# A change to a kernel

A Trainium2 kernel in raw Bass. Each change is traced through the code before it is run; then its result is given, and at the end why.

## The inputs

From the reference program:

~~~python
D_MODEL = 1024
BATCH = 1
SEQ = 256
DEPTH = 2
CHUNK = 64
HEAD_DIM = 64
RWKV_HEADS = 8
SB_HEADS = 8
RWKV_W = RWKV_HEADS * HEAD_DIM
SB_W = SB_HEADS * HEAD_DIM
D_MIX = RWKV_W + SB_W
DECAY_RANK = 32
ICLR_RANK = 32
VRES_RANK = 32
GATE_RANK = 96
D_FF = 3584
N_EXPERTS = 8
TOP_K = 2
SB_BLOCK = 128
NORM_EPS = 1e-6
LNX_EPS = 64e-5
DECAY_SCALE = math.exp(-0.5)
kernel_name = 'hybrid_rwkv7_stickbreaking_moe_block'
_drawn_inputs = setup_inputs
def setup_inputs(seed: int = 0) -> dict:
    key = jax.random.key(seed)
    ks = jax.random.split(key, DEPTH + 1)
    params = {'x': jax.random.normal(ks[0], (BATCH, SEQ, D_MODEL), jnp.float32)}
    for l in range(DEPTH):
        params.update(_init_layer(ks[l + 1], l))
    return params
def setup_inputs(seed=0):
    import zlib
    import numpy as np
    out = dict(_drawn_inputs(seed))
    spreads = {}
    factors = {}
    for name, (base, spread) in spreads.items():
        noise = np.random.default_rng([zlib.crc32(name.encode()), seed]).standard_normal(out[name].shape)
        drawn = base * np.exp(spread * noise) if base else spread * noise
        out[name] = __import__('jax').numpy.asarray(drawn.astype(out[name].dtype))
    for name, factor in factors.items():
        out[name] = (out[name] * factor).astype(out[name].dtype)
    return out
~~~

## The kernel

This version passes the check below. Parts that the changes do not touch are left out, as marked.

~~~python
import math
from contextlib import ExitStack
import numpy as np
import concourse.bass as bass
import concourse.mybir as mybir
F32, F32R, I32 = mybir.dt.float32, mybir.dt.float32r, mybir.dt.int32
ALU, ACT, AX = mybir.AluOpType, mybir.ActivationFunctionType, mybir.AxisListType
P = 128
TOK, D, F = 256, 1024, 3584
TT = TOK // P
KD = D // P
HD = 64
# ... lines 13 to 23 left out
FT = 256
# ... lines 25 to 43 left out
sq_done ms_done rstd_done xn_ready xT_mm xT_act xT_dve
mw_loaded0 mw_loaded1 mw_loaded2 mw_loaded3 wo_loaded w_hi w_lo proj_mm shift_act shifted sb_copied lw_ready
# ... lines 46 to 60 left out
dve_step act_step pool_step""".split()
class Stream:
    def __init__(self, s, part, token_tiles, slot0, credit):
        self.T, self.slot0, self.credit = token_tiles, slot0, credit
# ... lines 65 to 77 left out
def build(nc, a, out):
    with ExitStack() as ctx:
        s = {n: ctx.enter_context(nc.semaphore(n)) for n in SIGNALS}
        mw_loaded = [s[f"mw_loaded{i}"] for i in range(4)]
        bank = [ctx.enter_context(nc.psum_tensor(f"bank{i}", [P, 512], F32)) for i in range(8)]
# ... lines 83 to 101 left out
        xT_hi, = place(at, ("xT_hi", [KD, TOK], F32R))
        at = top[0]
        xT_lo, = place(at, ("xT_lo", [KD, TOK], F32R))
# ... lines 105 to 135 left out
        xg_hi, xg_small, y_small = place(starts["xT_hi"], ("xg_hi", [KD, BIG], F32R),
# ... lines 137 to 163 left out
        w_lo, = place(starts["raw_gu"], ("w_lo", [2, KD, 2 * FT], F32R))
# ... lines 165 to 205 left out
        def post_tmp(m, t, half):
            return scr[:, t, half] if m == 2 else xn_half(t, half)
        ff = Stream(s, "ff_", 2, 1, 0)
        def each_pair(eng, step):
            step(0, False, True)
            eng.wait_ge(s["table_ready"], 2)
            last_pair = eng.value_load(table[0:1, LAST_AT:LAST_AT + 1], min_val=NE // 2 - 1,
                                       max_val=MAX_PAIRS - 1)
            with eng.Fori(1, last_pair) as i:
                step(i, False, False)
            step(last_pair, True, False)
            return last_pair
        FIRST_BIG_BANKS = (3, 4)
        def first_big(j):
            return bank[FIRST_BIG_BANKS[j]][:, 0:4 * BIG].rearrange("p (k n) -> p k n", n=BIG)
        SCATTER_BANKS, LAST_BANKS, LAST_SEL_BANK = (2, 7, 3, 4), (2, 0, 3, 4), 1
        def merge_no(l, level, r):
            return (l * (LEVELS - 1) + level - 1) * 2 + r
        halves = [slice(i * HD, (i + 1) * HD) for i in range(2)]
        def chunk(c):
            return slice(c * HD, (c + 1) * HD)
        def head(h):
            return slice(h * HD, (h + 1) * HD)
        def pair_of_heads(g):
            return slice(g * P, (g + 1) * P)
        Y_BANKS, G_BANKS, AT_BANKS, BK_BANKS = (2, 0), (3, 1), (4, 0), (4, 5, 4)
        def squares(of, r):
            return of[:, r].rearrange("p h q n -> p (h q) n")
        def direct(r):
            return ddT[:, r, 0].rearrange("p h q n -> p (h q) n")[:, :, 0:HB]
        def turned(r):
            return ddT[:, r, 0].rearrange("p h q n -> p (h q) n")[:, :, HB:HD]
        def whole(r):
            return ddT[:, r, 1].rearrange("p h q n -> p (h q) n")
        def level_no(l, level, r):
            return (l * (LEVELS - 2) + level - 1) * 2 + r
        def turned_no(l, level, r):
            return (l * (LEVELS - 1) + level) * 2 + r
        def compact(b):
# ... lines 245 to 251 stand in the diff
        block = ctx.enter_context(nc.Block())
        PIECES = 13
        PRODUCED = (2, 4, 6, 8, 10, 12, 14, 16, 18, 20, 22, 23, 25)
        PROJ = PRODUCED[-1]
        def piece_width(l, p):
            return width(l) - 3 * RW if p == 6 else FT
        def piece_at(l, p):
            return p * FT if p <= 6 else width(l) + (p - 7) * FT
        def piece_slot(l, p):
            return (p + 2 * l) % 4
        def piece_load(l, p):
            return sum(piece_slot(m, q) == piece_slot(l, p) for m in range(l + 1) for q in range(PIECES)
                       if (m, q) <= (l, p))
        def piece_used(eng, l, p):
            eng.wait_ge(s["proj_mm"], PROJ * l + PRODUCED[p])
        def in_raw(of, l, p):
# ... lines 268 to 274 stand in the diff
        def load_rows(eng, l):
            eng.wait_ge(s["prepared"], l + 1)
            nl = width(l) - 3 * RW - LO_WA
            def row(name, count, ap):
                eng.dma_start(rows[l][ROW[name]:ROW[name] + count], ap).then_inc(s["params_loaded"], 16)
            row("mu", 12, L("mu", l)[0:3 * RW].rearrange("(r p) -> r p", p=P))
            eng.dma_start(rows[l][12:13, 0:LO_WA], L("mu", l)[3 * RW:3 * RW + LO_WA].unsqueeze(0)
                          ).then_inc(s["params_loaded"], 16)
            eng.dma_start(rows[l][13:14, 0:nl], L("mu", l)[3 * RW + LO_WA:width(l)].unsqueeze(0)
                          ).then_inc(s["params_loaded"], 16)
            for name in ("decay0", "iclr0", "k_k", "k_a", "lnx_g", "lnx_b", "sb_g") + ("vres0",) * l:
                row(name, G, L(name, l).rearrange("(r p) -> r p", p=P))
            row("r_k", G, L("r_k", l).rearrange("(r q) p -> r (q p)", q=2))
            row("mix_pre", KD, L("mix_pre", l).rearrange("(r p) -> r p", p=P))
            row("ffn_pre", KD, L("ffn_pre", l).rearrange("(r p) -> r p", p=P))
        @block.sync
        def _(sp):
            sp.dma_start(x[:], a["x"][0].rearrange("(t p) d -> p t d", p=P)).then_inc(s["x_loaded"], 16)
            def mixer_loads(l):
                for p in range(PIECES):
                    if p >= 4:
                        piece_used(sp, l, p - 4)
                    elif l == 1:
                        sp.wait_ge(s["ff_gu_lo"], 2 * (NF - 1 + p // 2))
                    src = L("w_in", l)[:, piece_at(l, p):piece_at(l, p) + piece_width(l, p)]
                    sp.dma_start(in_raw(raw_gu, l, p), src.rearrange("(k p) n -> p k n", p=P)
                                 ).then_inc(mw_loaded[piece_slot(l, p)], 16)
                    if l == 0 and p == 3:
                        sp.wait_ge(s["params_loaded"], 16 * 13)
                        load_rows(sp, 1)
                for half in range(2):
                    piece_used(sp, l, 11 + half)
                    sp.dma_start(raw_gu[:, (9 * l + 7 + half) % 2],
                                 L("w_out", l)[:, half * RW:(half + 1) * RW].rearrange("(k p) n -> p k n", p=P)
                                 ).then_inc(s["wo_loaded"], 16)
            def load_gu(q, slot, wg, wu, f):
                for n, w in enumerate((wg, wu)):
                    sp.dma_start(raw_gu[:, slot, :, n * FT:(n + 1) * FT],
                                 w.rearrange("(k p) n -> p k n", p=P)[:, :, bass.ds(f * FT, FT)]
                                 ).then_inc(q.gu_loaded[slot], 16)
# ... lines 315 to 318 left out
            def slot_ff(f):
                return (f + ff.slot0) % 2
            dense = [L("ff_gate", 0), L("ff_up", 0), L("ff_down", 0)]
            for f in range(2):
                out_half_used(sp, 0, f)
                load_gu(ff, slot_ff(f), dense[0], dense[1], f)
            sp.wait_ge(s["yT_done"], NC)
            load_d(ff, slot_ff(0), dense[2], 0)
            for f in range(2, 4):
                sp.wait_ge(s["ff_gu_lo"], 2 * (f - 1))
                load_gu(ff, slot_ff(f), dense[0], dense[1], f)
                if f > 2:
                    sp.wait_ge(s["ff_d_lo"], f - 2)
                load_d(ff, slot_ff(f - 1), dense[2], f - 1)
            with sp.Fori(2, NF // 2) as j:
                for v in range(2):
                    sp.wait_ge(s["ff_gu_lo"], 4 * j + 2 * v - 2)
                    load_gu(ff, slot_ff(v), dense[0], dense[1], 2 * j + v)
                    sp.wait_ge(s["ff_d_lo"], 2 * j + v - 2)
                    load_d(ff, slot_ff(v + 1), dense[2], 2 * j + v - 1)
            sp.wait_ge(s["ff_d_lo"], NF - 2)
            load_d(ff, slot_ff(NF - 1), dense[2], NF - 1)
            mixer_loads(1)
            out_half_used(sp, 1, 0)
            def load_columns(name, slot, w, u):
# ... lines 344 to 346 left out
                else:
                    for piece in range(2):
                        k = slice(piece * KD // 2, (piece + 1) * KD // 2)
# ... lines 350 to 415 left out
        def _(pool):
# ... lines 417 to 474 left out
            def zero_squares(l):
                nc.gpsimd.memset(keys0[:], 0.0).then_inc(s["squares_zero"], 1)
                pool.wait_ge(s["proj_mm"], PROJ * (l + 1))
# ... lines 478 to 505 left out
        def _(act):
# ... lines 507 to 531 left out
            def norm(n):
                l, gain = n // 2, ROW["ffn_pre" if n % 2 else "mix_pre"]
                for k in range(KD):
# ... lines 535 to 538 left out
                    dst = xT_hi[:, k] if n < 3 else xnT[:, k]
                    nc.scalar.activation(dst, src, ACT.Copy, scale=cols[l][:, gain + k:gain + k + 1]
                                         ).then_inc(s["xT_act"], 1)
            def high_parts(n, t):
                l, gain = n // 2, ROW["ffn_pre" if n % 2 else "mix_pre"]
                for k in range(KD):
                    act.wait_ge(s["xT_mm"], 4 * n + 2 * t + k // 4 + 1)
                    nc.scalar.activation(xT_hi[:, k, t * P:(t + 1) * P], turned_rows(t, k), ACT.Copy,
                                         scale=cols[l][:, gain + k:gain + k + 1]).then_inc(s["xT_act"], 1)
            def split_w(l, p):
                act.wait_ge(mw_loaded[piece_slot(l, p)], 16 * piece_load(l, p))
# ... lines 550 to 553 left out
                nc.scalar.copy(in_hi(l, p), in_raw(raw_gu, l, p)).then_inc(s["w_hi"], 1)
            def mixer(l):
                def block_bank(b, m=P, n=TOK):
                    return bank[4 + b % 4][0:m, 0:n]
                def shift(b):
                    act.wait_ge(s["proj_mm"], PROJ * l + b + 1)
# ... lines 560 to 563 left out
                def copy(b):
                    act.wait_ge(s["proj_mm"], PROJ * l + b + 1 + b // 22)
# ... lines 566 to 631 left out
                def sb_out(p):
                    act.wait_ge(s["o_mm"], l * G + p + 1)
                    for hh, rows_ in enumerate(halves):
                        nc.scalar.copy(yo[rows_, G + p], bank[6 + hh][rows_, 0:TOK]).then_inc(s["o_copied"], 1)
# ... lines 636 to 639 left out
                def keys_copied(r, hh):
# ... lines 641 to 643 left out
                    for i, rows_ in enumerate(quarters):
                        nc.scalar.copy(keys[r][rows_, hh, :, quarters[i % 2]], got[rows_, :, 0:HB])
# ... lines 646 to 655 left out
                def w_copy(c):
                    act.wait_ge(s["w_mm"], NC * l + c + 1)
                    rows_ = halves[c % 2]
                    nc.scalar.copy(wsb[rows_], bank[4 + c // 2][rows_]).then_inc(s["w_copied"], 1)
                def u_copy(c):
                    act.wait_ge(s["u_mm"], NC * l + c + 1)
                    rows_ = halves[c % 2]
                    nc.scalar.copy(uv[rows_, c], bank[0][rows_]).then_inc(s["u_copied"], 1)
# ... lines 664 to 667 left out
                def tok_copies(pair):
                    act.wait_ge(s["tok_mm"], 2 * l + pair + 1)
                    for c in (2 * pair, 2 * pair + 1):
                        rows_ = halves[1 - c % 2]
                        nc.scalar.copy(uv[rows_, c], bank[2 + pair][rows_]).then_inc(s["tok_ready"], 1)
# ... lines 673 to 749 left out
            def mixer_to_dense():
# ... lines 751 to 754 left out
                split_gu(ff, ff.slot0, 0, 1, first=True, pieces=(0,))
                norm_tile(1, 1)
                split_gu(ff, ff.slot0, 0, 1, first=True, pieces=(1,))
# ... lines 758 to 771 left out
            def split_gu(q, slot, tile, load, first=False, pieces=(0, 1)):
                act.wait_ge(q.gu_loaded[slot], load * 32)
                if not first:
                    act.wait_ge(q.gu_mm, tile * q.T - q.T)
                for piece in pieces:
                    k = slice(piece * KD // 2, (piece + 1) * KD // 2)
                    nc.scalar.copy(gu_hi[:, slot, k], raw_gu[:, slot, k]).then_inc(q.gu_hi, 1)
# ... lines 779 to 790 left out
            def tiles(q, f0, load0, u0, local, next_split=True):
                for w in range(2):
                    slot, nxt = (w + q.slot0) % 2, (w + 1 + q.slot0) % 2
                    if next_split or w == 0:
                        split_gu(q, nxt, f0 + w + 1, load0 + 1 + w, first=local + w == 0)
                    for t in range(q.T):
# ... lines 797 to 799 left out
                        if not (local == 0 and w == 0 and t == 0):
                            hT_of(q, u - 1, 1 - v)
                        if t == 0 and w and not next_split:
                            split_d(q, slot, f0 + w, load0 + 1, first=local + w < 2)
                    if next_split or not w:
                        split_d(q, slot, f0 + w, load0 + 1, first=local + w < 2)
# ... lines 806 to 814 left out
            tiles(ff, 0, 0, 0, 0)
            with act.Fori(1, NF // 2 - 1) as j:
                tiles(ff, 2 * j, j, 4 * j, 2)
            tiles(ff, NF - 2, NF // 2 - 1, 2 * NF - 4, 2, next_split=False)
            hT_of(ff, 2 * NF - 1, 1)
# ... lines 820 to 824 left out
            def split_gate(b):
                for piece in range(2):
                    act.wait_ge(s["big_gate_loaded" + "01"[piece]], b * 16 + 16)
                    k = slice(piece * KD // 2, (piece + 1) * KD // 2)
                    nc.scalar.copy(gate_hi[:, k], big_gate[:, k]).then_inc(s["big_gate_hi"], 1)
            def split_up(b):
                for piece in range(2):
                    act.wait_ge(s["big_up_loaded" + "01"[piece]], b * 16 + 16)
                    k = slice(piece * KD // 2, (piece + 1) * KD // 2)
                    nc.scalar.copy(up_hi[:, k], big_up[:, k]).then_inc(s["big_up_hi"], 1)
            def split_down(b):
                act.wait_ge(s["big_down_loaded"], b * 16 + 16)
                for piece in range(2):
                    c = slice(2 * piece, 2 * piece + 2)
                    nc.scalar.copy(down_hi[:, c], big_down[:, c]).then_inc(s["big_down_hi"], 1)
            def gathered(n, j):
                act.wait_ge(s["gather_mm"], n * 3 + j + 1)
                ks = slice(3 * j, min(3 * j + 3, KD))
# ... lines 843 to 914 left out
        def _(dve):
# ... lines 916 to 937 left out
            def norm(n):
                l, gain = n // 2, ROW["ffn_pre" if n % 2 else "mix_pre"]
                for k in range(KD):
# ... lines 941 to 945 left out
                    if n == 0:
                        dve.wait_ge(s["xT_act"], 2 * (k // 2) + 2)
                        STT(xT_lo[:, k], src, col, xT_hi[:, k].bitcast(F32), ALU.mult, ALU.subtract
                            ).then_inc(s["xT_dve"], 1)
                    else:
                        TSop(xnT[:, k], src, col, None, ALU.mult).then_inc(s["xT_dve"], 1)
            def low_parts(n, t):
                l, gain = n // 2, ROW["ffn_pre" if n % 2 else "mix_pre"]
                for k in range(KD):
                    rows_ = slice(t * P, (t + 1) * P)
                    dve.wait_ge(s["xT_act"], XT_DONE[n] + KD * t + 4 * (k // 4) + 4)
                    STT(xT_lo[:, k, rows_], turned_rows(t, k), cols[l][:, gain + k:gain + k + 1],
                        xT_hi[:, k, rows_].bitcast(F32), ALU.mult, ALU.subtract).then_inc(s["xT_dve"], 1)
            def split_w(l, p):
                dve.wait_ge(s["w_hi"], PIECES * l + p + 1)
                TTop(in_raw(w_lo, l, p), in_raw(raw_gu, l, p), in_hi(l, p).bitcast(F32), ALU.subtract
                     ).then_inc(s["w_lo"], 1)
# ... lines 963 to 1136 left out
                for k in range(G):
                    dve.wait_ge(s["rs_done"], 4 * l + k // 2 + 1)
                    STT(yo[:, G + k], yo[:, G + k], col("sb_g", k), sq_sb[:, k * TOK:(k + 1) * TOK], ALU.mult,
                        ALU.mult).then_inc(s["mixed"], 1)
                for i in range(2):
                    dve.wait_ge(s["mean_mm"], 2 * l + i + 1)
                    y2 = yo[:, 2 * i:2 * i + 2]
                    TTop(y2, y2, bank[i][:].rearrange("p (g n) -> p g n", g=2), ALU.subtract
                         ).then_inc(s["centred"], 1)
                dve.wait_ge(s["centred"], 2 * l + 2)
                for k in range(G):
                    dve.wait_ge(s["rs_done"], 4 * l + k // 2 + 3)
                    link(TTop(yo[:, k], yo[:, k], sq_rw[:, k * TOK:(k + 1) * TOK], ALU.mult))
                    link(TSop(yo[:, k], yo[:, k], col("lnx_g", k), col("lnx_b", k), ALU.mult, ALU.add))
                    link(TTop(yo[:, k], yo[:, k], rkv[:, k], ALU.add))
                    TTop(yo[:, k], yo[:, k], gate[:, k], ALU.mult).then_inc(s["mixed"], 1)
            def vscr(g):
                return ddT[:].rearrange("p r k h q n -> p (r k h q n)")[:, g * TOK:(g + 1) * TOK]
            def post_mean(m, t):
                dve.wait_ge(s["post_sq"], 4 * m + 2 * t + 2)
                link(TTop(ms[:, t:t + 1], pss[:, t, 0:1], pss[:, t, 1:2], ALU.add))
                TSop(ms[:, t:t + 1], ms[:, t:t + 1], 1.0 / D, NORM_EPS, ALU.mult, ALU.add
                     ).then_inc(s["post_ms"], 1)
            def post_scale(m, t):
                dve.wait_ge(s["post_rstd"], 2 * m + t + 1)
                dve.wait_ge(s["post_loaded"], 16 * (m + 1))
                for half in range(2):
                    last = STT(post_tmp(m, t, half), post_src(m, t, half), rstd[:, t:t + 1],
                               gpost[:, half * 512:(half + 1) * 512], ALU.mult, ALU.mult)
                link(last)
            def post_add(m, t):
                for half in range(2):
                    last = TTop(x_half(t, half), x_half(t, half), post_tmp(m, t, half), ALU.add)
                last.then_inc(s["x_ready"], 1)
            def post_tile(m, t):
                post_mean(m, t)
                post_scale(m, t)
                post_add(m, t)
            def mixer_to_dense():
                post_tile(0, 0)
# ... lines 1177 to 1185 stand in the diff
                post_mean(1, 0)
                post_scale(1, 0)
                post_mean(1, 1)
                post_add(1, 0)
                post_scale(1, 1)
                norm_mean(2, 0)
                post_add(1, 1)
                norm_scale(2, 0)
                norm_tile(2, 1)
                for t in range(TT):
                    low_parts(2, t)
            def post_then_norm(m):
                for t in range(TT):
                    post_tile(m, t)
                    norm_tile(m + 1, t)
                norm(m + 1)
            def split_gu(q, slot, tile, load, first=False, pieces=(0, 1)):
                for piece in pieces:
                    dve.wait_ge(q.gu_hi, 2 * tile + piece + 1)
                    k = slice(piece * KD // 2, (piece + 1) * KD // 2)
                    TTop(gu_lo[:, slot, k], raw_gu[:, slot, k], gu_hi[:, slot, k].bitcast(F32), ALU.subtract
                         ).then_inc(q.gu_lo, 1)
            def split_d(q, slot, tile, load, first=False):
                dve.wait_ge(q.d_hi, tile + 1)
                TTop(d_lo[:, slot], raw_d[:, slot], d_hi[:, slot].bitcast(F32), ALU.subtract
                     ).then_inc(q.d_lo, 1)
            def h_of(q, u, v):
                dve.wait_ge(q.silu, u + 1)
                TTop(h[:, v], silu[:, v], bank[v][:, FT:2 * FT], ALU.mult).then_inc(q.h_done, 1)
            def hT_of(q, u, v):
                dve.wait_ge(q.hT_hi, u + 1)
                TTop(hT_lo[:, v], bank[2 + v][:, 0:2 * P].rearrange("p (c n) -> p c n", n=P),
                     hT_hi[:, v].bitcast(F32), ALU.subtract).then_inc(q.hT_lo, 1)
            def tiles(q, f0, load0, u0, local, next_split=True):
                for w in range(2):
                    slot, nxt = (w + q.slot0) % 2, (w + 1 + q.slot0) % 2
                    if next_split or w == 0:
                        split_gu(q, nxt, f0 + w + 1, None)
                    for t in range(q.T):
                        v = (w * q.T + t) % 2
                        u = u0 + w * q.T + t
                        h_of(q, u, v)
                        if not (local == 0 and w == 0 and t == 0):
                            hT_of(q, u - 1, 1 - v)
                        if t == 0 and w and not next_split:
                            split_d(q, slot, f0 + w, None)
                    if next_split or not w:
                        split_d(q, slot, f0 + w, None)
# ... lines 1234 to 1240 left out
            for rows_ in halves:
                nc.vector.tensor_copy(score_mask[rows_], up_mask[rows_, :, rows_])
            nc.vector.tensor_reduce(eps[:, 2:4], ident[:].rearrange("p (h a n) -> p a h n", a=2, n=HB), AX.XY, ALU.add)
            link(nc.vector.memset(level_mask[:], 0.0))
            for i, rows_ in enumerate(quarters):
                nc.vector.tensor_copy(first_mask[rows_], wide_masks[rows_, 0, rows_])
                nc.vector.tensor_copy(level_mask[rows_, :, i % 2], wide_masks[rows_, 1:LEVELS - 1, rows_])
                last = nc.vector.tensor_copy(ident2[rows_], ident[rows_, rows_])
# ... lines 1249 to 1253 left out
            tiles(ff, 0, 0, 0, 0)
            with dve.Fori(1, NF // 2 - 1) as j:
                tiles(ff, 2 * j, j, 4 * j, 2)
            tiles(ff, NF - 2, None, 2 * NF - 4, 2, next_split=False)
            hT_of(ff, 2 * NF - 1, 1)
# ... lines 1259 to 1266 left out
            def split_gate(b):
                for piece in range(2):
                    dve.wait_ge(s["big_gate_hi"], b * 2 + piece + 1)
                    k = slice(piece * KD // 2, (piece + 1) * KD // 2)
                    TTop(gate_lo[:, k], big_gate[:, k], gate_hi[:, k].bitcast(F32), ALU.subtract
                         ).then_inc(s["big_gate_lo"], 1)
            def split_up(b):
                for piece in range(2):
                    dve.wait_ge(s["big_up_hi"], b * 2 + piece + 1)
                    k = slice(piece * KD // 2, (piece + 1) * KD // 2)
                    TTop(up_lo[:, k], big_up[:, k], up_hi[:, k].bitcast(F32), ALU.subtract
                         ).then_inc(s["big_up_lo"], 1)
            def split_down(b, pieces=(0, 1)):
                for piece in pieces:
                    dve.wait_ge(s["big_down_hi"], b * 2 + piece + 1)
                    c = slice(2 * piece, 2 * piece + 2)
# ... lines 1283 to 1386 left out
            def select(n):
                for t in range(TT):
                    for at, width_ in ((n, slice(0, BIG)), (n + SMALL_AT, slice(BIG, SEL))):
# ... lines 1390 to 1402 left out
            def gathered(n, j):
                dve.wait_ge(s["xg_small"], n * 3 + j + 1)
                ks = slice(3 * j, min(3 * j + 3, KD))
# ... lines 1406 to 1451 left out
        @block.tensor
        def _(pe):
            mm = nc.tensor.matmul
            def columns(l):
                pe.wait_ge(s["params_loaded"], 16 * (13 + 14 * l))
                nc.tensor.transpose(bank[6 * (1 - l)][:, 0:NROWS], rows[l][0:NROWS, :], ident[0:NROWS, 0:NROWS]
                                    ).then_inc(s["cols_mm"], 1)
            def norm(n):
                for t in range(TT):
                    if n == 0 and t:
                        columns(0)
                    elif t:
                        keep_busy(bank[7], NORM_BUSY[0])
                    pe.wait_ge(s["xn_ready"], 2 * n + t + 1)
                    for k in range(KD):
                        at_c = (k % 2) * TOK + t * P
                        last = nc.tensor.transpose(bank[k // 2][:, at_c:at_c + P],
                                                   xn[:, t, k * P:(k + 1) * P], ident[:])
                        if t and k % 2:
                            last.then_inc(s["xT_mm"], 1)
                if n:
                    keep_busy(bank[7], NORM_BUSY[1])
            def turn_tile(n, t):
                pe.wait_ge(s["xn_ready"], 2 * n + t + 1)
                for k in range(KD):
                    last = nc.tensor.transpose(turned_rows(t, k), xn[:, t, k * P:(k + 1) * P], ident[:])
                    if k % 4 == 3:
                        last.then_inc(s["xT_mm"], 1)
            def mixer(l):
                W = lambda half: raw_gu[:, (9 * l + 7 + half) % 2]
                def split(p):
                    pe.wait_ge(s["w_lo"], PIECES * l + p + 1)
                def project(b, p, c0, m):
                    if l == 0 and b == 2:
                        pe.wait_ge(s["cols_ready"], 1)
                    if b >= 4:
                        if b - 4 < 14:
                            pe.wait_ge(s["shifted"], 14 * l + b - 3)
                        else:
# ... lines 1491 to 1498 stand in the diff
                    last.then_inc(s["proj_mm"], 1)
                    return last
                def project_piece(p, b):
# ... lines 1502 to 1528 stand in the diff
                project(12, 6, 0, LO_WA)
                project(13, 6, LO_WA, low_m(l, 13))
                project_piece(7, 14)
                pe.wait_ge(s["ups_loaded"], [48, 112][l])
                pe.wait_ge(s["lw_ready"], 2 * l + 1)
                for g in range(G):
                    ch = slice(g * P, (g + 1) * P)
                    mm(bank[g][:, 0:TOK], up_dec[0:LO_WA, ch], lw[0:LO_WA, 0], start=True, stop=True)
                    mm(bank[g][:, TOK:2 * TOK], up_icl[0:LO_WA, ch], lw[0:LO_WA, 0], start=True, stop=True
                       ).then_inc(s["upA_mm"], 1)
                project_piece(8, 16)
                pe.wait_ge(s["lw_ready"], 2 * l + 2)
                mg = low_m(l, 13)
                for g in range(G):
                    pe.wait_ge(s["dec_done"], l * G + g + 1)
                    ch = slice(g * P, (g + 1) * P)
                    last = mm(bank[g][:, 0:TOK], up_gate[0:mg, ch], lw[0:mg, 1], start=True, stop=True)
                    if l:
                        last = mm(bank[g][:, TOK:2 * TOK], up_vres[0:mg, ch], lw[0:mg, 1], start=True,
                                  stop=True)
                    last.then_inc(s["upB_mm"], 1)
                split(9)
                project(18, 9, 0, P)
                pe.wait_ge(s["kksq_done"], l + 1)
                pe.wait_ge(s["gate_done"], (l + 1) * G)
                for i in range(2):
                    last = mm(bank[i][:], heads1[:], rn[:, 2 * i:2 * i + 2], start=True, stop=True)
                last.then_inc(s["kkn_mm"], 1)
                project(19, 9, P, P)
                project_piece(10, 20)
                def project_sbv(p):
                    split(p)
                    hi, lo = in_hi(l, p), in_raw(w_lo, l, p)
                    for t in range(TT):
                        pe.wait_ge(s["sb_copied"], 10 * l + 5 + t)
                        tok, o = slice(t * P, (t + 1) * P), bank[6 + t][:, (p - 11) * FT:(p - 10) * FT]
                        for k in range(KD):
                            mm(o, xT_hi[:, k, tok], hi[:, k], start=k == 0, stop=False, skip_group_check=True)
                            mm(o, xT_hi[:, k, tok], lo[:, k], start=False, stop=False, skip_group_check=True)
                            last = mm(o, xT_lo[:, k, tok], hi[:, k], start=False, stop=k == KD - 1,
                                      skip_group_check=True)
                        if p > 11 or t:
                            last.then_inc(s["proj_mm"], 1)
# ... lines 1572 to 1655 left out
                def at_block(hh, q):
                    return slice((4 * hh + q) * HB, (4 * hh + q + 1) * HB)
# ... lines 1658 to 1667 left out
                def y_corner(r):
                    pe.wait_ge(s["dd_ready"], turned_no(l, LEVELS - 2, r) + 1)
                    for hh, q in blocks:
                        for i in range(2):
                            rows_ = quarters[2 * i]
                            last = mm(bank[Y_BANKS[r]][quarters[2 * i + 1], at_block(hh, q)], corner[rows_, r, hh, q, 0:HB],
                                      ddT[rows_, r, 0, hh, q, 0:HB], start=True, stop=True, skip_group_check=True)
# ... lines 1675 to 1691 left out
                def corner_products(r):
                    pe.wait_ge(s["ddT_ready"], turned_no(l, LEVELS - 2, r) + 1)
                    pe.wait_ge(s["y_copied"], merge_no(l, LEVELS - 1, r) + 1)
                    for hh, q in blocks:
                        for i in range(2):
                            rows_ = quarters[2 * i + 1]
                            last = mm(bank[G_BANKS[r]][quarters[2 * i], at_block(hh, q)], ysb[rows_, r, hh, q, 0:HB],
                                      ddT[rows_, r, 0, hh, q, HB:HD], start=True, stop=True, skip_group_check=True)
# ... lines 1700 to 1727 left out
                def u_products(c):
                    pe.wait_ge(s["w_copied"], NC * l + c + 1)
                    rows_ = halves[c % 2]
                    for h in range(2 * G):
                        r, hh, q = h // 4, h % 2, 2 * (h // 2 % 2) + c // 2
                        last = mm(bank[0][rows_, head(h)], ddT[rows_, r, 1, hh, q], wsb[rows_, head(h)], start=True,
# ... lines 1734 to 1809 left out
                u_products(2)
                old_state(2)
                sb_o(3)
                y_out(1)
                y_from_state(2)
                state_products(2)
                pe.wait_ge(s["sq2_done"], 2 * l + 1)
                head_means(sq_sb, 6)
                w_state(3)
                u_products(3)
                y_out(2)
                y_from_state(3)
                y_out(3)
                def project_out(t, half, ks, first=False, final=False):
                    for n, k in enumerate(ks):
                        pe.wait_ge(s["mixed"], l * KD + (k - G if k >= G else k + G) + 1)
                        last = mm(post_src(2 * l, t, half), yo[:, k, t * P:(t + 1) * P],
                                  W(half)[:, k], start=first and n == 0, stop=final and n == len(ks) - 1)
                    if final:
                        last.then_inc(s["wo_mm"], 1)
                recurrent, attended = range(G), range(G, KD)
                pe.wait_ge(s["wo_loaded"], 32 * (l + 1))
                project_out(0, 0, attended, first=True)
                pe.wait_ge(s["yT_done"], (l + 1) * NC)
                for i in range(2):
                    mm(bank[i][:], heads64[:], yo[:, 2 * i:2 * i + 2], start=True, stop=True
                       ).then_inc(s["mean_mm"], 1)
                project_out(0, 1, attended[:-1], first=True)
                pe.wait_ge(s["sq2_done"], 2 * l + 2)
                head_means(sq_rw, 2)
                project_out(0, 1, attended[-1:])
                project_out(1, 0, attended, first=True)
                project_out(0, 0, recurrent, final=True)
                project_out(0, 1, recurrent, final=True)
                project_out(1, 1, attended, first=True)
                project_out(1, 0, recurrent, final=True)
                if l == 0:
                    turn_tile(1, 0)
                project_out(1, 1, recurrent, final=True)
            def first_products(q):
                pe.wait_ge(s["xT_dve"], XT_DONE[1] + KD)
                keep_busy(bank[7], DENSE_BUSY)
# ... lines 1852 to 1860 stand in the diff
                    last = mm(bank[0][:], xT_hi[:, k, 0:P], gu_lo[:, q.slot0, k], start=False, stop=k == KD - 1)
                last.then_inc(q.gu_mm, 1)
                pe.wait_ge(s["xT_dve"], XT_DONE[1] + 2 * KD)
            def gu_products(q, u, v, slot, wait_split, tile, wait_bank):
                if wait_split:
                    pe.wait_ge(q.gu_lo, 2 * tile + 1)
                if wait_bank:
                    pe.wait_ge(q.h_done, u - 1)
                t = v
                for k in range(KD):
                    if wait_split and k == KD // 2:
                        pe.wait_ge(q.gu_lo, 2 * tile + 2)
                    hi = xT_hi[:, k, t * P:(t + 1) * P]
                    lo = xT_lo[:, k, t * P:(t + 1) * P]
                    mm(bank[v][:], hi, gu_hi[:, slot, k], start=k == 0, stop=False)
                    mm(bank[v][:], hi, gu_lo[:, slot, k], start=False, stop=False)
                    last = mm(bank[v][:], lo, gu_hi[:, slot, k], start=False, stop=k == KD - 1)
                last.then_inc(q.gu_mm, 1)
            def transposes(q, u, v):
                pe.wait_ge(q.h_done, u + 1)
                for c in range(2):
                    last = nc.tensor.transpose(bank[2 + v][:, c * P:(c + 1) * P], h[:, v, c * P:(c + 1) * P],
                                               ident[:])
                last.then_inc(q.tr_mm, 1)
            def down_products(q, u, v, slot, tile, wait_split, first, final):
                pe.wait_ge(q.hT_lo, u + 1)
                if wait_split:
                    pe.wait_ge(q.d_lo, tile + 1 + q.credit)
                y0 = 4 + 2 * (v if q.T == 2 else 0)
                for half in range(2):
                    cl = slice(half * 512, (half + 1) * 512)
                    for c in range(2):
                        o = bank[y0 + half][:]
                        st, fi = first and c == 0, final and c == 1
                        mm(o, hT_hi[:, v, c], d_hi[:, slot, c, cl], start=st, stop=False)
                        mm(o, hT_hi[:, v, c], d_lo[:, slot, c, cl], start=False, stop=False)
                        last = mm(o, hT_lo[:, v, c], d_hi[:, slot, c, cl], start=False, stop=fi)
                last.then_inc(q.dn_mm, 1)
            def tiles(q, f0, load0, u0, local, next_split=True):
                for w in range(2):
                    slot = (w + q.slot0) % 2
                    for t in range(q.T):
                        i = w * q.T + t
                        v, u, ul = i % 2, u0 + i, local * q.T + i
                        if local or w or t:
                            gu_products(q, u, v, slot, t == 0, f0 + w, ul >= 2)
                        else:
                            first_products(q)
                        if ul >= 1:
                            if ul >= 3:
                                pe.wait_ge(q.hT_lo, u - 1)
                            transposes(q, u - 1, 1 - v)
                        if ul >= 2:
                            back = 2 // q.T
                            down_products(q, u - 2, v, (w - back + q.slot0) % 2, f0 + w - back, t == 0,
                                          ul - 2 < q.T, False)
            def tiles_end(q, u_end, f_end):
                pe.wait_ge(q.hT_lo, u_end - 1)
                transposes(q, u_end - 1, 1)
                slot_last = (NF - 1 + q.slot0) % 2
                slot_prev = slot_last if q.T == 2 else 1 - slot_last
                down_products(q, u_end - 2, 0, slot_prev, f_end - 2 // q.T, True, False, True if q.T == 2
                              else False)
                down_products(q, u_end - 1, 1, slot_last, f_end - 1, q.T == 1, False, True)
            def keep_busy(at, products):
                for _ in range(products):
                    mm(at[:, 0:P], ident[:], ident[:], start=True, stop=True, skip_group_check=True)
            pe.wait_ge(s["prepared"], 3)
            norm(0)
            mixer(0)
            tiles(ff, 0, 0, 0, 0)
            with pe.Fori(1, NF // 2 - 1) as j:
# ... lines 1933 to 1940 stand in the diff
            pe.wait_ge(s["xT_dve"], XT_DONE[3] + 4)
            pe.wait_ge(s["router_loaded"], 16)
            for t in range(TT):
                for k in range(KD):
                    last = mm(bank[6][:, t * NE:(t + 1) * NE], xnT[:, k, t * P:(t + 1) * P], router[:, k],
                              start=k == 0, stop=k == KD - 1)
            last.then_inc(s["router_mm"], 1)
            keep_busy(bank[5], ROUTE_BUSY[0])
            pe.wait_ge(s["picks_done"], 1)
            picked = route[:, 6].rearrange("p (t e) -> p t e", t=TT)
            mm(bank[7][:, 0:NE], up_mask[:, 1], picked[:, 0], start=True, stop=True).then_inc(s["small_gate_mm"], 1)
            mm(bank[7][:, NE:2 * NE], ones[:], picked[:, 0], start=True, stop=False).then_inc(s["small_up_mm"], 1)
            mm(bank[7][:, NE:2 * NE], up_mask[:, 1], picked[:, 1], start=False, stop=True
               ).then_inc(s["small_down_mm"], 1)
            mm(bank[7][:, 32:32 + NE], ones[:], picked[:, 0], start=True, stop=False)
            mm(bank[7][:, 32:32 + NE], ones[:], picked[:, 1], start=False, stop=True
               ).then_inc(s["counts_mm"], 1)
            pe.wait_ge(s["hn_ready"], 1)
            def gather(n, j):
                if j == 0:
                    pe.wait_ge(s["sel_done"], n + 2)
                for k in range(3 * j, min(3 * j + 3, KD)):
                    for t in range(TT):
                        last = mm(bank[(0, 1, 5)[j]][:, (k - 3 * j) * SEL:(k - 3 * j + 1) * SEL],
                                  xn[:, t, k * P:(k + 1) * P], sel[:, t], start=t == 0, stop=t == TT - 1)
                return last
            def big_columns(at, hi_w, lo_w, ready, b):
                for k in range(KD):
                    if k % (KD // 2) == 0:
                        pe.wait_ge(s[ready], b * 2 + k // (KD // 2) + 1)
                    o = bank[at][0:BIG]
                    mm(o, xg_hi[:, k], hi_w[:, k], start=k == 0, stop=False)
                    mm(o, xg_hi[:, k], lo_w[:, k], start=False, stop=False)
                    last = mm(o, xg_lo[:, k, 0:BIG], hi_w[:, k], start=False, stop=k == KD - 1)
                return last
            def small_columns(c0, w):
                for k in range(KD):
                    for z in range(2):
                        last = mm(bank[5][z * HD:(z + 1) * HD, c0:c0 + FB // 2], xg_small[:, k],
                                  w[:, k, z * FB // 2:(z + 1) * FB // 2], start=k == 0, stop=k == KD - 1,
# ... lines 1981 to 1994 left out
            def big_rows(b, first, final):
                pe.wait_ge(s["big_hT_lo"], b + 1)
                for c in range(4):
                    if c % 2 == 0:
                        pe.wait_ge(s["big_down_lo"], b * 2 + c // 2 + 1)
                    for half in range(2):
                        cl = slice(half * 512, (half + 1) * 512)
                        o = bank[3 + half][0:BIG]
                        mm(o, hT_big_hi[:, c], down_hi[:, c, cl], start=first and c == 0, stop=False)
                        mm(o, hT_big_hi[:, c], down_lo[:, c, cl], start=False, stop=False)
                        last = mm(o, hT_big_lo[:, c], down_hi[:, c, cl], start=False, stop=final and c == 3)
# ... lines 2006 to 2015 left out
            keep_busy(bank[5], ROUTE_BUSY[1])
# ... lines 2017 to 2047 left out
            def pair_step(i, last, first):
# ... lines 2049 to 2095 left out
                for n in (2, 3, 0, 1) if last else range(4):
                    at = LAST_BANKS[n] if last else SCATTER_BANKS[n]
                    t, rows_ = n // 2, slice((n % 2) * HD, (n % 2 + 1) * HD)
                    mm(bank[at][:], selT_small[rows_, t], y_small[rows_], start=False, stop=True
# ... lines 2100 to 2115 left out
~~~

## The check

Each version is built for the chip and then run in the instruction-level simulator with its race detector on. The run must end, and the outputs must be finite and agree with the reference within bounds. A version can fail by a data race, a semaphore race, a deadlock, NaN or inf, wrong values, a read of memory that it has not written, or a refusal by the build. The simulator fills memory that was never written with NaN and refuses most reads of bytes that still belong to an earlier tile. The race detector takes semaphore waits and drains, with what follows from them, as order. Queue order serves between TensorE's matmuls and transposes, except in the row-tile case below; on another engine it does not order a compute instruction's write after an earlier compute instruction's read, whatever the distance. It also counts as data races, when nothing orders them, two engines on one PSUM bank and 32-partition quadrant, reads included; two matmuls from different row tiles of one tiling mode into one bank and quadrant; and two Pool instructions in which different Q7 cores both read or both write the same 16 partitions, the cores being counted from each operand's start partition. A wait on an engine's compute instruction covers its earlier compute instructions. Most reads of SBUF or PSUM bytes last written under another tensor's name are refused, padding included.

## Change 1, to the kernel above

~~~diff
--- before.py
+++ after.py
@@ -245,7 +245,7 @@
             return bank[b][:, 0:2 * 4 * HB].rearrange("p (b n) -> p b n", n=HB)
         quarters = [slice(i * HB, (i + 1) * HB) for i in range(4)]
         NORM_BUSY, ROUTE_BUSY = (21, 3), (19, 4)
-        DENSE_BUSY, MIXER_BUSY = 30, 50
+        DENSE_BUSY, MIXER_BUSY = 24, (33, 4, 5)
         XT_DONE = (0, KD, 3 * KD, 5 * KD)
         def turned_rows(t, k):
             return bank[2 * t + k // 4][:, k % 4 * P:(k % 4 + 1) * P]
@@ -268,7 +268,7 @@
             slot = piece_slot(l, p)
             return of[:, slot // 2, :, slot % 2 * FT:slot % 2 * FT + piece_width(l, p)]
         def in_hi(l, p):
-            slot = p % 4
+            slot = p % 4 if l else piece_slot(l, p)
             return (w_hi01, w_hi23)[slot // 2][:, slot % 2, :, 0:piece_width(l, p)]
         def out_half_used(eng, l, half):
             eng.wait_ge(s["wo_mm"], 4 * l + 3 + half)
@@ -1177,9 +1177,8 @@
                 norm_tile(1, 0)
                 low_parts(1, 0)
                 post_tile(0, 1)
-                split_gu(ff, ff.slot0, 0, None, pieces=(0,))
                 norm_tile(1, 1)
-                split_gu(ff, ff.slot0, 0, None, pieces=(1,))
+                split_gu(ff, ff.slot0, 0, None)
                 low_parts(1, 1)
             def dense_to_mixer():
                 split_w(1, 0)
@@ -1491,8 +1490,8 @@
                             pe.wait_ge(s["sb_copied"], 10 * l + b - 17)
                     hi, lo, o = in_hi(l, p), in_raw(w_lo, l, p), bank[4 + b % 4][0:m, 0:TOK]
                     for k in range(KD):
-                        if l == 0 and b == 0:
-                            pe.wait_ge(s["xT_dve"], k + 1)
+                        if b == 0:
+                            pe.wait_ge(s["xT_dve"], XT_DONE[2] + KD + k + 1 if l else k + 1)
                         mm(o, hi[:, k, c0:c0 + m], xT_hi[:, k], start=k == 0, stop=False)
                         mm(o, lo[:, k, c0:c0 + m], xT_hi[:, k], start=False, stop=False)
                         last = mm(o, hi[:, k, c0:c0 + m], xT_lo[:, k], start=False, stop=k == KD - 1)
@@ -1502,27 +1501,8 @@
                     split(p)
                     for i in range(2):
                         project(b + i, p, i * P, P)
-                def project_tile(b, t):
-                    hi, lo, cl = in_hi(l, 0), in_raw(w_lo, l, 0), slice(b * P, (b + 1) * P)
-                    rows_ = slice(t * P, (t + 1) * P)
-                    o = bank[4 + b][:, rows_]
-                    for k in range(KD):
-                        pe.wait_ge(s["xT_dve"], XT_DONE[2] + KD * t + k + 1)
-                        mm(o, hi[:, k, cl], xT_hi[:, k, rows_], start=k == 0, stop=False)
-                        mm(o, lo[:, k, cl], xT_hi[:, k, rows_], start=False, stop=False)
-                        last = mm(o, hi[:, k, cl], xT_lo[:, k, rows_], start=False, stop=k == KD - 1)
-                    if t:
-                        last.then_inc(s["proj_mm"], 1)
                 for p in range(6):
-                    if l and p == 0:
-                        split(0)
-                        for b in range(2):
-                            project_tile(b, 0)
-                        turn_tile(2, 1)
-                        for b in range(2):
-                            project_tile(b, 1)
-                    else:
-                        project_piece(p, 2 * p)
+                    project_piece(p, 2 * p)
                     if l == 0 and p == 3:
                         columns(1)
                 split(6)
@@ -1852,9 +1832,10 @@
                 for k in range(KD):
                     if k % 4 == 0:
                         pe.wait_ge(q.gu_hi, k // 4 + 1)
+                        if k:
+                            turn_tile(1, 1)
                     for of in (xT_hi, xT_lo):
                         mm(bank[0][:], of[:, k, 0:P], gu_hi[:, q.slot0, k], start=k == 0 and of is xT_hi, stop=False)
-                turn_tile(1, 1)
                 for k in range(KD):
                     if k % 4 == 0:
                         pe.wait_ge(q.gu_lo, k // 4 + 1)
@@ -1933,8 +1914,10 @@
                 tiles(ff, 2 * j, j, 4 * j, 2)
             tiles(ff, NF - 2, None, 2 * NF - 4, 2)
             tiles_end(ff, 2 * NF, NF)
-            keep_busy(bank[2], MIXER_BUSY)
-            turn_tile(2, 0)
+            keep_busy(bank[4], MIXER_BUSY[0])
+            for t in range(TT):
+                turn_tile(2, t)
+                keep_busy(bank[4], MIXER_BUSY[1 + t])
             mixer(1)
             norm(3)
             pe.wait_ge(s["xT_act"], XT_DONE[3] + 4)
~~~

### Trace

1. The hunks, in order.
 - Constants: `DENSE_BUSY` goes 30 to 24; `MIXER_BUSY` goes 50 to `(33, 4, 5)`.
 - `in_hi`: the slot expression.
 - DVE `mixer_to_dense`: `split_gu` piece 0 moves behind `norm_tile(1, 1)`; semaphores `gu_hi`, `gu_lo`.
 - PE `project`: a per-k `xT_dve` wait for b = 0 in both layers.
 - PE mixer: `project_tile` is removed, and with it the `turn_tile(2, 1)` inside mixer(1); banks 4, 5 and 2, 3.
 - PE `first_products`: `turn_tile(1, 1)` moves to k = 4; banks 2, 3 beside bank 0.
 - PE main: `keep_busy` moves from bank 2 to bank 4, now with three calls; both tiles are turned before `mixer(1)`.

2. `DENSE_BUSY` is used as `keep_busy(bank[7], DENSE_BUSY)`, which loops over `range(products)`, so 24 is simply fewer matmuls. The printed uses of `MIXER_BUSY` are `MIXER_BUSY[0]` and `MIXER_BUSY[1 + t]` with t = 0, 1. Indices 0, 1 and 2 exist in the tuple.

3. `in_hi`: for l = 0, `piece_slot(0, p)` is (p + 0) % 4 = p % 4; for l = 1 the expression is p % 4. Pieces 0, 6 and 12 give 0, 2 and 0 either way. The addresses are those of the old code.

4. DVE `split_gu`. Could it block something? It waits for `gu_hi` >= 1, then >= 2. ACT issues piece 0, `norm_tile(1, 1)`, then piece 1. Its splits wait only for `gu_loaded`, since `first=True`. DVE now runs its half of `norm_tile(1, 1)` without standing behind `gu_hi` >= 1, which removes a wait and adds none. PE reads `gu_lo` after `wait_ge(q.gu_lo, k // 4 + 1)`, and the counts remain 1 and 2. `low_parts(1, 1)` still follows.

5. `turn_tile(1, 1)` inside `first_products`. At k = 4 PE waits for `gu_hi` >= 2, then `xn_ready` >= 2*1 + 1 + 1 = 4. Is there a cycle? `gu_hi` = 2 comes after ACT's `norm_tile(1, 1)`, whose printed neighbours need no result of the turn, and the first `xT_act` work on tile 1 needs `xT_mm` later. DVE's second piece needs only `gu_hi`. No cycle appears. The transposes write `turned_rows(1, k)`, banks 2 and 3, while the accumulation open in bank 0 lies elsewhere. The Trainium skill's PSUM page limits a `first_mm` clear to the written bank, so bank 0 keeps its bits. Banks 2 and 3 are free: their last data, from `head_means(sq_rw, 2)`, was read before the `mixed` increments that `project_out` waited for.

6. `project` with b = 0 and l = 1. The wait is `XT_DONE[2] + KD + k + 1` = 24 + 8 + k + 1: 33 for k = 0, 37 for k = 4, 40 for k = 7. `low_parts(2, 0)` brings `xT_dve` to 32, and `low_parts(2, 1)` adds one per k. At 33, k = 0 of both tiles is ready in `xT_lo`. Each DVE piece waited for ACT's `xT_act`, so `xT_hi` is covered too. For l = 0 the wait is k + 1, as before. b = 1 comes after b = 0 and is covered by 40. The `proj_mm` increments stay one for b = 0 and one for b = 1.

7. Removal of `project_tile`: its waits are replaced by those of step 6, and `split(0)` comes with `project_piece(0, 0)`. `turn_tile(2, 1)` is now called in main before `mixer(1)` and waits for `xn_ready` >= 6. DVE reaches this through `norm_tile(2, 1)`, which no projection of layer 1 precedes in the printed list. No hang is found here.

8. `keep_busy(bank[4], MIXER_BUSY[0])`. It stands directly after `tiles_end(ff, 2 * NF, NF)`. What does bank 4 hold then? In `down_products`, `y0 = 4 + 2 * (v if q.T == 2 else 0)`, and `ff = Stream(s, "ff_", 2, 1, 0)` has T = 2. For v = 0 the target `bank[y0 + half]` is bank 4 and bank 5; for v = 1 it is 6 and 7. `tiles_end` calls `down_products(q, u_end - 2, 0, ...)` and then v = 1. Bank 4 is therefore the finished dense sum of token tile 0, columns 0 to 511.

9. Who consumes it? DVE runs `post_mean(1, 0)` and `post_scale(1, 0)`, the latter with `STT(post_tmp(m, t, half), post_src(m, t, half), rstd...)`, and `post_mean` waits for `post_sq`, squares taken from the same sum. `post_src` is defined in left-out lines, but the finished product stands only where `down_products` put it. Those reads can begin only after the final `dn_mm` increments, at or after the end of the accumulation.

10. Is there a PE wait between `tiles_end` and the new writes? `keep_busy` contains only `mm(at[:, 0:P], ident[:], ident[:], start=True, stop=True, ...)`, with no `wait_ge`. PE issues 33 such matmuls into bank 4 columns 0 to 127, all four quadrants, straight after the last `last.then_inc(q.dn_mm, 1)`. The first PE wait on the consumers is `xn_ready` >= 5 in `turn_tile(2, 0)`, behind the 33 matmuls. Nothing orders the reads of bank 4 for tile 0 against these writes. The old bank 2 held only transposed h, last read by `hT_of` before `hT_lo`, which `down_products` had waited for.

11. The PSUM page of the skill says that a TensorE write beside a ScalarE or VectorE read in one bank and quadrant collides, and start=True overwrites the elements named. The values would also become identity columns, but the unordered access is what a race detector meets first.

12. The later calls, 4 and 5 matmuls into bank 4, come after `xn_ready` >= 5 and >= 6, when tile 0's sum has been consumed. Block 0 of layer 1 then overwrites the bank on the same queue. These two hold.

13. Weighing: the semaphore counts, turns and projection waits all close. The one fault is the first `keep_busy` on bank 4, on every schedule unordered with the post-norm reads of the dense output. The forecast is a data race on PSUM bank 4, with wrong values as its consequence.

Verdict before the run: it fails with a data race (chance of passing: 4 in 100).

### Result

The version failed with a data race.

~~~text
PsumBankConflict: PSUM bank conflict (core 0): Activation READ(bank4) and the earlier PE WRITE(bank4) both use PSUM bank 4, partitions 0-31, and nothing orders them: the earlier instruction is PE instruction #2476 and engine Activation is only synchronized with PE instructions through #2460.
Prior Instruction I-6803 :  PE Matmult out=[dt.float32@bank4_set:[[512, 128], [1, 128]]] in=[dt.float32@ident_60_set:[[128, 128], [1, 128]], dt.float32@ident_60_set:[[128, 128], [1, 128]]] start_tensor_calc=True stop_tensor_calc=True tile_size=(128, 128) tile_position=(0, 0) 
Current Instruction I-1826 : ACT Activation wait:S[ff_dn_mm]>=27 out=[dt.float32@xn_50_set:[[2048, 128], [1, 512]], dt.float32@pss_75_set:[[4, 128], [1, 1]]] in=[dt.float32@bank4_set:[[512, 128], [1, 512]], 0, 1, 0] func=ActivationFunctionType.Square  update:S[post_sq]++1
~~~

## Trying a fix

Steps 8 to 10 found it: the PE write is a `keep_busy(bank[4], MIXER_BUSY[0])` matmul, #2476; the ACT Square waits only for `ff_dn_mm` >= 27, hence PE through #2460. The filler needs a drained bank; bank 2 is one, as step 10 shows.

~~~diff
--- before.py
+++ after.py
@@ -1915,5 +1915,5 @@
             tiles(ff, NF - 2, None, 2 * NF - 4, 2)
             tiles_end(ff, 2 * NF, NF)
-            keep_busy(bank[4], MIXER_BUSY[0])
+            keep_busy(bank[2], MIXER_BUSY[0])
             for t in range(TT):
                 turn_tile(2, t)
~~~

Both readers of bank 2's transposed h finish before `hT_lo`, which `down_products` waits for, so the 33 matmuls meet no open read. `turn_tile(2, 1)` later overwrites bank 2 on the same queue. The calls with 4 and 5 products stay on bank 4, behind `xn_ready` >= 5 and 6. No count changes. What remains is the left-out `norm_scale` and ACT order, which could hide a second fault; a pass is likely. Chance of passing: 88 in 100.

The patched version passed the check.

The pass confirms that moving the first fillers off the unread dense sum cures the fault, without added waits; the patched version was not run on a chip. Of the change, only the choice of bank for those 33 products is given up. It also bears out the later fillers on bank 4 in this run, though the account of their order, in step 12 and in the try, rests on left-out `norm_scale` lines, as the try says. No other printed place needs mending.

## Why change 1 failed

The check's rule decides: two engines on one PSUM bank and quadrant need an order, reads included. Before the change the fillers wrote a bank whose readers `down_products` had already waited for through `hT_lo`.

A run on a chip could go wrong as well: the Trainium skill's PSUM page gives a `PSUM_COLLISION` error and wrong reads, and the fillers can overwrite the sum before it is read (not run).

The trace in hindsight. The forecast was right. Step 10 decided it, with the live data supplied by step 8.

Step 9 is false in "Those reads can begin only after the final `dn_mm` increments". With `NF` = 3584 / 256 = 14 and two token tiles the count ends at 28, while the Square waits for 27, so it may start while tile 1 is still being summed in banks 6 and 7.

Step 9 leaned on the left-out `post_src`; the message's read of `bank4` settles that for the Square. Step 5 leaned on left-out ACT lines. The patched version keeps the order that step 5 judged, the turn at k = 4 behind the `gu_hi` wait, and its pass supports that step. Step 12's judgement of the two later calls is supported in the same way.

To carry over. When filler matmuls move to another PSUM bank, find the last result written there and check that semaphore order, direct or through other engines, puts every other engine's access to that bank and quadrant before the first filler or after the last.
